# A change to a kernel

A Trainium2 kernel in raw Bass. Each change is traced through the code before it is run; then its result is given, and at the end why.

## The inputs

From the reference program:

~~~python
D_MODEL = 1024
BATCH = 1
SEQ = 256
DEPTH = 2
GRID_W = 64
CTX_LEN = 256
N_MIXERS = 4
HEAD_DIM = 64
ATTN_SCALE = HEAD_DIM ** -0.5
ROPE_THETA = 10000.0
NORM_EPS = 1e-6
Q_BLOCK = 128
N_MOD = 6
DA_HEADS = D_MODEL // (2 * HEAD_DIM)
NA_HEADS = D_MODEL // HEAD_DIM
NA_ROWS_MAX = 8
NA_COLS = 16
LRU_WIDTH = D_MODEL
LRU_BLOCK = 256
LRU_BLOCKS = LRU_WIDTH // LRU_BLOCK
LRU_CONV = 4
LRU_C = 8.0
GQA_Q_HEADS = D_MODEL // HEAD_DIM
GQA_KV_HEADS = GQA_Q_HEADS // 4
D_FF = 4 * D_MODEL
N_FOX = 6
N_DSA = 5
N_SB = 5
N_IDX_HEADS = 8
IDX_DIM = 64
TOPK_MAX = 256
N_MEM = 256
N_CA_HEADS = 4
CA_HEAD_DIM = 128
D_FF_2 = 2816
N_BRANCH = 3
HALF_STEP = 0.5
FGATE_BIAS_OFFSET = 3.0
FOX_W = N_FOX * HEAD_DIM
DSA_W = N_DSA * HEAD_DIM
SB_W = N_SB * HEAD_DIM
CA_W = N_CA_HEADS * CA_HEAD_DIM
IN_SPLITS = (3 * FOX_W, N_FOX, 3 * DSA_W, N_IDX_HEADS * IDX_DIM, IDX_DIM, N_IDX_HEADS, 3 * SB_W, N_BRANCH * D_MODEL)
_drawn_inputs = setup_inputs
def setup_inputs(seed=0):
    out = dict(first_inputs(seed))
    for name, value in second_inputs(seed + 1).items():
        if name != "x":
            out[name + "_2"] = value
    return out
def setup_inputs(seed=0):
    import zlib
    import numpy as np
    out = dict(_drawn_inputs(seed))
    spreads = {}
    factors = {'norm1_g': 6.374,
     'norm2_g': 3.005,
     'a_q_norm_g': 8.0,
     'a_k_norm_g': 8.0,
     'a_lambda_q1': 4.54,
     'a_lambda_k1': 5.833,
     'a_lambda_q2': 4.504,
     'a_lambda_k2': 5.464,
     'a_subln_g': 5.749,
     'b_q_norm_g': 8.0,
     'b_k_norm_g': 8.0,
     'b_rpb': 8.0,
     'ffn1_norm_2': 4.157,
     'mix_norm_2': 2.883,
     'b_fgate_2': 49.704,
     'ca_norm_2': 8.0,
     'mem_norm_2': 8.0,
     'ffn2_norm_2': 5.457,
     'final_norm_2': 7.895}
    for name, (base, spread) in spreads.items():
        noise = np.random.default_rng([zlib.crc32(name.encode()), seed]).standard_normal(out[name].shape)
        drawn = base * np.exp(spread * noise) if base else spread * noise
        out[name] = jnp.asarray(drawn.astype(out[name].dtype))
    for name, factor in factors.items():
        out[name] = (out[name] * factor).astype(out[name].dtype)
    return out
~~~

## The kernel

This version passes the check below. Parts that the changes do not touch are left out, as marked.

~~~python
import math
from contextlib import ExitStack
import numpy as np
import concourse.bass as bass
from concourse import mybir
F32 = mybir.dt.float32
F32R = mybir.dt.float32r
I32 = mybir.dt.int32
ALU = mybir.AluOpType
ACT = mybir.ActivationFunctionType
P = 128
D = 1024
KT = D // P
S = 256
CTX = slice(0, S)
LAT = slice(S, 2 * S)
ALL = slice(0, 2 * S)
# ... lines 18 to 58 left out
def _rows():
    n = 0
    for name, count in (("norm1", 16), ("norm2", 16), ("bmod", 96), ("ffn1", 16), ("mix", 16),
# ... lines 62 to 68 left out
def constant_pack():
    parts = []
    def put(name, a):
        full = np.zeros((P, a.shape[1]), np.float32)
        full[: a.shape[0]] = a
        CONST[name] = (sum(x.shape[1] for x in parts), a.shape[1])
# ... lines 75 to 89 left out
    put("cos", np.cos(ang.astype(np.float32)).T[pair])
    put("sin", np.sin(ang.astype(np.float32)).T[pair])
# ... lines 92 to 124 left out
        assert key not in self.where, key
# ... lines 126 to 133 left out
    def nth(self, key):
        return self.where[key] + 1
# ... lines 136 to 146 left out
def units(kind):
    if kind == "diff":
        return [(h, t, 512 if t >= 2 else 256) for h in range(DA_HEADS) for t in (2, 3, 0, 1)]
    if kind == "mem":
        return [(h, t, 256) for h in range(CA_HEADS) for t in range(2)]
    return [(h, t, P * (t + 1)) for h in range(N_FOX + N_DSA) for t in range(2)]
MASK_FROM = 3
NEAR_STEPS = [(pair, t) for pair in range(NA_HEADS // 2) for t in range(2)]
def head_norm(i, lag):
    h, rest = divmod(i - lag, 4)
    return h if rest == 0 and 0 <= h < DA_HEADS else None
def stick_step(i, lag):
    h, rest = divmod(i - lag, 2)
    return h if rest == 0 and 0 <= h < N_SB else None
# ... lines 161 to 166 stand in the diff
    if i < STICK_FROM:
        return i
    j = STICK_FROM + (i - STICK_FROM) // 2
    return j if (i - STICK_FROM) % 2 == 0 and j < LATE_GATES else None
def search_part(i):
    if i < 4:
        return 0, i, 4
    return (1, i - 4, 8) if i < STICK_FROM else None
def modulation_step(i):
    places = (0, 1, 3, 5, 6)
    n = QK_MOD + i // 8 * 5 + (places.index(i % 8) if i % 8 in places else -99)
    return n if QK_MOD <= n < LATER_MOD else None
MOD_GROUPS = ((0, FIRST_MOD), (FIRST_MOD, 16), (FIRST_MOD + 16, 16), (FIRST_MOD + 32, 8))
# ... lines 180 to 182 left out
def modulation_group(n):
    return next((g, n - first) for g, (first, count) in enumerate(MOD_GROUPS) if first <= n < first + count)
HEAD_NORM_STEPS = 4 * DA_HEADS + 9
NORMS = ([("n1", 0), ("n2", 0), ("n1", 1), ("n2", 1), ("nm",)]
         + [key for l in range(DEPTH) for key in ((("f", l, 1), "n"), ("mix", l), ("ca", l), (("f", l, 2), "n"))] + [("fin",)])
POOLED = [(("f", l, which), "n") for l in range(DEPTH) for which in (1, 2)] + [("fin",)]
OUT_SPLITS = (4 * DA_HEADS + 2, 4 * DA_HEADS + 6)
def program(nc, I, out):
    ctx = ExitStack()
    with ctx:
# ... lines 193 to 195 left out
        def over(name, shape, at, dt=F32):
            where[name] = at
            return nc.alloc_sbuf_tensor_at(name, shape, dt, offset=at)
        def place(name, shape, dt=F32):
            t = over(name, shape, here[0], dt)
            here[0] += (4 * int(np.prod(shape[1:])) + 31) // 32 * 32
# ... lines 202 to 220 left out
        con = place("con", [P, PACK.shape[1]])
# ... lines 222 to 253 left out
        def C(name):
            a, n = CONST[name]
            return con[:, a:a + n]
# ... lines 257 to 280 left out
        def own_rows(h):
            return slice(h % 2 * HEAD, h % 2 * HEAD + HEAD)
# ... lines 283 to 289 left out
        def backward(x):
            return bass.AP(tensor=x.tensor, offset=x.offset + P - 1, ap=[list(x.ap[0]), [P, x.shape[1] // P], [-1, P]])
# ... lines 292 to 311 left out
        a_full, a_free = sem("a_full"), sem("a_free")
        v_full, v_free = sem("v_full"), sem("v_free")
        A, V = Pool(pa, a_full, a_free), Pool(pv, v_full, v_free)
# ... lines 315 to 379 left out
        WHOLE = slice(0, P)
        def block_of(tiles, width, *parts, split=True):
            blocks.append((split, tiles, width, parts))
        def columns(w, c0, n, split=True):
            tiles = w.shape[0] // P
# ... lines 385 to 423 left out
        def head_out(w, heads, last=slice(0, HEAD)):
# ... lines 425 to 430 left out
        def second_weights(l):
# ... lines 432 to 455 left out
            head_out(I["w_sb_out_2"][l], N_SB, slice(HEAD, P))
# ... lines 457 to 492 left out
        def wide_queries(key, j):
            return (2 * j, 2 * j + 1) if key[0][0] == "dsa" and j < N_DSA // 2 else ()
# ... lines 495 to 500 left out
        def stick_place(h):
            if h == N_SB - 1:
                return slice(HEAD, P), O_AT["dsa"] + N_DSA // 2
            return slice(h % 2 * HEAD, h % 2 * HEAD + HEAD), O_AT["sb"] + h // 2
# ... lines 505 to 509 left out
        def put_rows(name, src):
            r, n = ROWS[name], src.shape[0]
# ... lines 512 to 516 left out
        for name, key in (("norm1", "norm1_g"), ("norm2", "norm2_g"), ("bmod", "b_mod"), ("ffn1", "ffn1_norm_2"),
                          ("mix", "mix_norm_2"), ("ca", "ca_norm_2"), ("mem", "mem_norm_2"), ("ffn2", "ffn2_norm_2"),
# ... lines 519 to 521 left out
        for name, key in (("aq", "a_q_norm_g"), ("ak", "a_k_norm_g"), ("bq", "b_q_norm_g"), ("bk", "b_k_norm_g")):
# ... lines 523 to 531 left out
        def _(pe):
            seen = Seen()
            state = {"block": 0, "raw": 0, "split": 0, "used": 0}
            def mm(o, lhsT, rhs, start, stop, full=None):
                m = nc.tensor.matmul(o, lhsT=lhsT, rhs=rhs, start=start, stop=stop)
                if full is not None:
                    m.then_inc(full, 1)
            def turn(o, x, full=None):
                m = nc.tensor.transpose(o, x, C("ident"))
                if full is not None:
# ... lines 542 to 556 left out
            def used(pool, key, block=None):
                done[state["block"] if block is None else block] = (pool.full, pool.nth(key))
            def passes(o, a, b, first, last):
                for j, (x, y) in enumerate(((a[0], b[1]), (a[1], b[0]), (a[0], b[0]))):
                    m = nc.tensor.matmul(o, lhsT=x, rhs=y, start=first and j == 0, stop=last and j == 2)
# ... lines 562 to 571 left out
            def group(pool, key, o, pairs):
# ... lines 573 to 575 left out
                for i, (a, b, ready) in enumerate(pairs):
                    if ready is not None:
# ... lines 578 to 584 left out
            def quarters(at, rows=lambda k: slice(0, P)):
                return lambda k: (quarter(HTh, at(k))[rows(k), :], quarter(HTl, at(k))[rows(k), :])
            def linear(pool, key, n0, offsets, x, N, ready=False, rows=lambda k: slice(0, P), tile_ready=lo_ready,
                       between=lambda k: None, wide=(P, P, P, P)):
                wh, wl = split_slot()
                tiles = wh.shape[1]
# ... lines 591 to 622 left out
            LAT_TOKS = [slice(S + t * P, S + (t + 1) * P) for t in range(2)]
            X_TOKS = [(X_AT, t) for t in range(2)]
            CTX_TOKS = [slice(t * P, (t + 1) * P) for t in range(2)]
            def norm(key, tcols):
                N = tcols.stop - tcols.start
                if key in POOLED:
                    group(A, key, lambda b: b[:, 0:N],
                          [(C("ones")[:, 0:P], squares(0)[:, 0:N],
                            lambda: pe.wait_ge(sum_ready, seen.more(sum_ready, KT - 2))),
                           (C("ones")[:, 0:P], squares(KT - 1)[:, 0:N],
                            lambda: pe.wait_ge(sq_ready, seen.more(sq_ready, KT)))])
                    return
                group(A, key, lambda b: b[:, 0:N],
                      [(C("ones")[:, 0:P], squares(k)[:, 0:N], lambda: pe.wait_ge(sq_ready, seen.more(sq_ready)))
# ... lines 637 to 644 left out
            def turn_rows(key, rows):
                if V.taken():
                    pe.wait_ge(v_free, V.taken())
                n = rows.shape[0]
                m = nc.tensor.transpose(V.take(key)[:, 0:n], rows, C("ident")[0:n, 0:n])
# ... lines 650 to 662 left out
            def fold_group(g):
                pe.wait_ge(mod_copied, g + 1)
                if A.taken():
                    pe.wait_ge(a_free, A.taken())
# ... lines 667 to 689 left out
            def attention(tag, kind, todo, scores, values, dv, o_rows, also=lambda i: None, behind=lambda i: None):
                for i in range(len(todo) + 3):
                    if i < len(todo):
                        for m in range(2 if kind == "diff" else 1):
                            pairs = scores(*todo[i], m)
                            if V.taken():
                                pe.wait_ge(v_free, V.taken())
                            b = V.take((tag, "S", i, m))
                            for j, (q, k, *where) in enumerate(pairs):
                                last = j == len(pairs) - 1
                                mm(b[:, where[0] if where else slice(0, todo[i][2])], q, k, j == 0, last,
                                   v_full if last else None)
                    if i:
                        behind(i - 1)
                    if 0 <= i - 2 < len(todo):
                        u = i - 2
                        n = todo[u][2] // P
                        pe.wait_ge(pn_ready, seen.more(pn_ready))
                        if A.taken():
                            pe.wait_ge(a_free, A.taken())
                        b = A.take((tag, "T", u))
                        src = Pb[:, u % 3 * 2, :]
                        for t in range(n):
                            turn(b[:, t * P:(t + 1) * P], src[:, t * P:(t + 1) * P], a_full if t == n - 1 else None)
                    if i >= 3:
                        u = i - 3
                        h, qt, nk = todo[u]
                        pe.wait_ge(a_free, A.nth((tag, "T", u)))
                        r = o_rows(h)
                        group(V, (tag, "O", u), lambda b: b[r, 0:P],
                              [(values(h, t), PT[:, u % 2, t * P:(t + 1) * P], None) for t in range(nk // P)])
                    also(i)
                behind(len(todo) + 2)
            def sub(h):
                return slice(h % 2 * HEAD, h % 2 * HEAD + HEAD)
            def plain_scores(q, k):
                return lambda h, t, n, m: [(q[sub(h), h // 2, t * P:(t + 1) * P], k[sub(h), h // 2, 0:n])]
            def near_attention(tag):
                for s in range(len(NEAR_STEPS) + 3):
# ... lines 729 to 735 left out
                    if 0 <= s - 2 < len(NEAR_STEPS):
                        for m in range(2):
                            ready = pn_ready if m else dv_ready
                            pe.wait_ge(ready, seen.more(ready))
                            if A.taken():
                                pe.wait_ge(a_free, A.taken())
# ... lines 742 to 745 left out
                    if s >= 3:
                        pair, t = NEAR_STEPS[s - 3]
                        pe.wait_ge(a_free, A.nth((tag, "T", s - 3, 1)))
# ... lines 749 to 757 left out
            def first_layer(i):
# ... lines 759 to 764 left out
                for j in range(order + 2):
# ... lines 766 to 781 left out
                    if 0 <= j - 1 < order:
                        c = tiles[j - 1][1]
                        n = c.stop - c.start
                        pe.wait_ge(a_free, A.nth(("qk", i, j - 1)))
                        group(A, ("qs", i, j - 1), lambda b: b[:, 0:n], [(C("block"), SQ[:, (j - 1) % 2, 0:n], None)])
                    if j >= order:
                        tokens_major(A, ("v", i, j - order), split_slot(), CTX_TOKS + LAT_TOKS)
                    if j >= 2 and i == 0:
                        pe.wait_ge(qn_ready, seen.more(qn_ready))
                        group(V, ("qr", i, j - 2), lambda b: b[:, 0:S], [(C("pairs"), tiles[j - 2][0][:, LAT], None)])
# ... lines 792 to 799 left out
                if i == 0:
                    pe.wait_ge(q_ready, seen.more(q_ready, order))
                    todo = units("diff")
                    pe.wait_ge(a_free, A.nth((("v", i, 3), 3)))
                    def head_sums(step_):
                        h = head_norm(step_, 8)
                        if h is not None:
                            pe.wait_ge(o_sq, seen.more(o_sq))
                            group(A, ("os", i, h), lambda b: b[:, 0:512], [(C("ones")[:, 0:P], SQ[:, h % 2, :], None)])
                        n = modulation_step(step_)
                        if n is not None:
# ... lines 811 to 813 left out
                    attention(("att", i), "diff", todo,
                              lambda h, t, n, m: [(Qa[m * HEAD:(m + 1) * HEAD, h, t * P:(t + 1) * P],
                                                   Ka[m * HEAD:(m + 1) * HEAD, h, 0:n])],
                              lambda h, t: Va[:, t, h * P:(h + 1) * P], P, lambda h: slice(0, P), behind=head_sums)
# ... lines 818 to 823 left out
                else:
                    pe.wait_ge(qn_ready, seen.more(qn_ready, order))
                    pe.wait_ge(a_free, A.nth((("v", i, 3), 3)))
                    near_attention(("att", i))
                    pe.wait_ge(v_free, V.nth((("att", i), "O", len(NEAR_STEPS) - 1)))
# ... lines 829 to 895 left out
            def rotate(tag, j, x):
                pe.wait_ge(a_free, A.nth((tag, j)))
                n = x.shape[0]
                group(V, (tag, j, "r"), lambda b: b[0:n, 0:S], [(C("halves")[0:n, 0:n], x, None)])
            def mixer(l):
                pe.wait_ge(const_late, 16)
                norm(("mix", l), LAT)
# ... lines 903 to 913 left out
                pe.wait_ge(a_free, A.nth(((("dsa", l), "qk"), 2)))
                if V.taken():
                    pe.wait_ge(v_free, V.taken())
                b = V.take(("iw", l))
                for t in range(2):
                    m = nc.tensor.transpose(b[:, t * N_IDX:(t + 1) * N_IDX], DQ[HEAD:LAST_Q, 2, t * P:(t + 1) * P],
                                            C("ident")[HEAD:LAST_Q, HEAD:LAST_Q])
                m.then_inc(v_full, 1)
                turns = rotations(l)
                def index(n):
                    for t, h in index_steps(n):
# ... lines 925 to 930 stand in the diff
                        pe.wait_ge(f_ready, seen.more(f_ready))
                        if V.taken():
                            pe.wait_ge(v_free, V.taken())
                        b = V.take(("cum", l))
# ... lines 935 to 941 stand in the diff
                for n in range(2):
                    tokens_major(A, ("sv", l, n), split_slot(), X_TOKS)
                    index(1 + n)
                pe.wait_ge(q_ready, seen.more(q_ready, len(turns) - 5))
                pe.wait_ge(ch_ready, seen.more(ch_ready))
                gate_weights = []
                def gate(j):
                    if j % 2 == 0:
                        gate_weights[:] = split_slot()
                    wh, wl = gate_weights
# ... lines 952 to 967 left out
                def mix_rows(h):
                    return slice(0, HEAD) if h == N_FOX + N_DSA - 1 else slice(0, P)
                def branch(br, columns_):
                    at, heads = ((O_AT["fox"], N_FOX), (O_AT["dsa"], N_DSA), (O_AT["sb"], N_SB))[br]
                    if br == 2:
                        rows = lambda k: slice(0, P) if k < 2 else stick_place(N_SB - 1)[0]
                        tile = lambda k: at + k if k < 2 else stick_place(N_SB - 1)[1]
                    else:
                        rows = lambda k: slice(0, P if 2 * k + 2 <= heads else HEAD)
# ... lines 977 to 979 left out
                def stick(step_):
                    h = stick_step(step_, 0)
                    if h is not None:
                        if V.taken():
                            pe.wait_ge(v_free, V.taken())
                        b = V.take(("z", l, h))
                        for t in range(2):
                            mm(b[:, t * S:(t + 1) * S], SK[sub(h), h // 2, t * P:(t + 1) * P], SQb[sub(h), h // 2, :],
                               True, True, v_full if t else None)
                    h = stick_step(step_, 4)
                    if h is not None:
                        pe.wait_ge(z_one, seen.more(z_one))
                        l1 = Z[:, h % 3, :]
                        if V.taken():
                            pe.wait_ge(v_free, V.taken())
                        b = V.take(("za", l, h))
                        mm(b[:, 0:S], C("later"), l1[:, 0:S], True, False)
                        mm(b[:, 0:S], C("ones")[:, 0:P], l1[:, S:2 * S], False, True)
                        mm(b[:, S:2 * S], C("later"), l1[:, S:2 * S], True, True, v_full)
                    h = stick_step(step_, 7)
                    if h is not None:
                        pe.wait_ge(z_att, seen.more(z_att))
                        r, c = slice(0, P), slice(h // 2 * P, h // 2 * P + P)
                        if h == N_SB - 1:
                            r, c = stick_place(h)[0], slice(h * HEAD, h * HEAD + HEAD)
                        group(V, ("zo", l, h), lambda b: b[r, 0:S],
                              [(SV[:, t, c], TMP[:, h % 2, t * S:(t + 1) * S], None) for t in range(2)])
                def behind(i):
                    if i < 2:
                        index(3 + i)
                    if gate_tile(i) is not None:
                        gate(gate_tile(i))
                pe.wait_ge(pads_ready, 1 if l == 0 else 2)
                attention(("mix", l, "att"), "mix", units("mix"), mix_scores, mix_values, HEAD,
                          mix_rows, lambda i: stick(i - STICK_FROM), behind)
                for i in range(len(units("mix")) + 3, MIX_STEPS):
                    stick(i - STICK_FROM)
# ... lines 1017 to 1025 left out
            def cross(l):
# ... lines 1027 to 1031 left out
                pe.wait_ge(a_free, A.nth((("cq", l), 1)))
                def scores(h, t, n, m):
                    if (h, t) == (2, 0):
                        pe.wait_ge(a_free, A.nth((("cq", l), 3)))
                    return [(CQ[:, h, t * P:(t + 1) * P], CK[:, h, 0:n])]
                def beside(i):
                    if i < 2:
                        tokens_major(A, ("cv", l, i), split_slot(), [(MEM_AT, t) for t in range(2)])
                    if i == 2:
                        linear(A, ("cq", l), 2, (0, P), hx, S)
                def values(h, t):
                    if t == 0:
                        pe.wait_ge(a_free, A.nth((("cv", l, h // 2), 1)))
                    return CV[:, t, h * P:(h + 1) * P]
                attention(("mem", l), "mem", units("mem"), scores, values, P, lambda h: slice(0, P), behind=beside)
                pe.wait_ge(v_free, V.nth((("mem", l), "O", len(units("mem")) - 1)))
# ... lines 1048 to 1061 left out
            for t in range(2):
                for half in range(2):
                    if A.taken():
                        pe.wait_ge(a_free, A.taken())
# ... lines 1066 to 1070 left out
        def _(act):
# ... lines 1072 to 1079 left out
            def prepare(parts=(0, 1)):
                p = prepared[0]
                if p == len(splits):
                    return
                prepared[0] += parts[-1]
                i = splits[p]
                if parts[0] == 0:
                    act.wait_ge(w_ready[i % RING], loaded(i))
                    if p >= SPLIT:
                        full, value = done[splits[p - SPLIT]]
                        act.wait_ge(full, value)
                for half in parts:
                    for rows, a, b in halves_of(i)[half]:
                        ins = nc.scalar.activation(Wh[rows, p % SPLIT, a:b], ring[rows, i % RING, a:b], ACT.Copy)
                    ins.then_inc(w_hi, 1)
# ... lines 1095 to 1114 left out
            def inverse_root(root, mean, sums, count):
                nc.scalar.activation(root, sums, ACT.Ln, bias=C("eps"), scale=1.0 / count).then_inc(log_ready, 1)
                nc.scalar.activation(mean, sums, ACT.Identity, bias=C("eps"), scale=1.0 / count)
                act.wait_ge(log_ready, seen.more(log_ready))
                nc.scalar.activation(root, root, ACT.Exp, scale=-0.5).then_inc(a_free, 1)
# ... lines 1120 to 1126 left out
            def norm(key, tcols, root, shift=None, mean=XQ[:, 0, :], split=False, layer=0, rest=False):
# ... lines 1128 to 1133 left out
                if shift is not None:
# ... lines 1135 to 1140 left out
            def copy(key, dst, src, scale=1.0, func=ACT.Copy):
                act.wait_ge(a_full, A.nth(key))
                b = A.bank(key)
                nc.scalar.activation(dst, src(b), func, scale=scale).then_inc(a_free, 1)
            def copy_group(g):
                first, count = MOD_GROUPS[g]
                act.wait_ge(mod_used, first + count)
# ... lines 1148 to 1150 left out
            def copy_folded(g):
# ... lines 1152 to 1156 left out
                nc.scalar.activation(modt[:, g % 2, 0:2 * n], b[:, 0:2 * n], ACT.Copy).then_inc(a_free, 1)
            def attention(tag, kind, todo, also=lambda i: None, after=lambda i: None):
                maps = 2 if kind == "diff" else 1
                for i in range(len(todo) + 2):
                    if i < len(todo):
                        n = todo[i][2]
                        for m in range(maps):
                            act.wait_ge(v_free, V.nth((tag, "S", i, m)))
                            nc.scalar.activation(Pb[:, i % 3 * 2 + m, 0:n], Lb[:, i % 2 * 2 + m, 0:n], ACT.Exp,
                                                 bias=nm[:, i % 2, m:m + 1], scale=-1.0,
                                                 accum_out=rs[:, i % 3, m:m + 1]).then_inc(p_ready, 1)
                    also(i)
                    if i >= 2:
                        u = i - 2
                        n = todo[u][2]
                        copy((tag, "T", u), PT[:, u % 2, 0:n], lambda b: b[:, 0:n])
                    after(i)
# ... lines 1174 to 1184 left out
            def first_layer(i):
# ... lines 1186 to 1200 left out
                for j in range(len(tiles) + 1):
# ... lines 1202 to 1204 left out
                    for t in ((0, 1) if j == 0 else (j,) if 1 < j < len(tiles) else ()):
# ... lines 1206 to 1211 left out
                        nc.scalar.activation(SQ[:, t % 2, 0:n], made, ACT.Square).then_inc(a_free, 1)
# ... lines 1213 to 1232 left out
                if i == 0:
                    todo = units("diff")
                    def head_norms(step_):
                        h = head_norm(step_, 7)
                        if h is not None:
                            act.wait_ge(v_free, V.nth((("att", i), "O", 4 * h + 3)))
                            nc.scalar.activation(SQ[:, h % 2, :], Oa[:, h, :], ACT.Square).then_inc(o_sq, 1)
                        h = head_norm(step_, 9)
                        if h is not None:
# ... lines 1242 to 1251 left out
                        if h is not None:
                            rounded(HTh[:, h, :], TMP[:, h % 2, :])
                    attention(("att", i), "diff", todo, head_norms)
# ... lines 1255 to 1257 left out
                else:
                    near_attention(("att", i))
# ... lines 1260 to 1293 left out
            def ffn(l, which):
# ... lines 1295 to 1305 left out
                if l == 0 and which == 1:
                    act.wait_ge(ang_ok, seen.more(ang_ok))
                    nc.scalar.activation(C("sin"), C("sin"), ACT.Sin).then_inc(rope_ok, 1)
                    nc.scalar.activation(C("cos"), C("cos"), ACT.Sin).then_inc(rope_ok, 1)
# ... lines 1310 to 1324 left out
            def index(l, n):
                for t, h in index_steps(n):
                    nk = P * (t + 1)
                    i = h + t * N_IDX
                    act.wait_ge(a_full, A.nth(("ix", l, t, h)))
                    b = A.bank(("ix", l, t, h))
                    if i >= 2:
                        act.wait_ge(ix_used, l * 2 * N_IDX + i - 1)
                    nc.scalar.activation(TMP[:, i % 2, 0:nk], b[:, 0:nk], ACT.Relu).then_inc(a_free, 1)
# ... lines 1334 to 1338 left out
            def section_values(key, dst, cut_, after=lambda n: None):
                n = dst.shape[2] - 256
# ... lines 1341 to 1343 left out
                after(0)
                for t in range(2):
# ... lines 1346 to 1350 left out
                    nc.scalar.activation(dst[:, t, 256:], b[:, cut_:cut_ + n], ACT.Copy).then_inc(a_free, 1)
                prepare()
                after(1)
            def section(tag, q, k):
                pairs_of((tag, "qk"), [x[:, t, :] for x, t in pair_tiles(q, k)], lambda j: SCALE if j < 3 else 1.0)
            def dsa_section(tag):
                for j, (x, t) in enumerate(pair_tiles(DQ, DK)):
                    if j == 2:
# ... lines 1359 to 1361 left out
                        nc.scalar.activation(x[HEAD:LAST_Q, t, :], b[HEAD:LAST_Q, 0:S], ACT.Copy).then_inc(a_free, 1)
# ... lines 1363 to 1366 left out
            def mixer(l):
                norm(("mix", l), LAT, RS, split=True, rest=True)
                for j in range(N_FOX):
# ... lines 1370 to 1374 left out
                    ins.then_inc(a_free, 1)
# ... lines 1376 to 1382 left out
                nc.scalar.activation(fg[:, :, :], fg[:, :, :], ACT.Ln, bias=C("ones")[:, 0:1]).then_inc(fe_ready, 1)
# ... lines 1384 to 1388 left out
                index(l, 0)
                section_values(("sv", l), SV, 256 - HEAD, lambda n: index(l, 1 + n))
                def stick(step_):
                    h = stick_step(step_, 1)
                    if h is not None:
                        act.wait_ge(v_free, V.nth(("z", l, h)))
                        e = ZL[:, h % 4, :]
                        step(nc.scalar.activation(e, Z[:, h % 3, :], ACT.Abs))
                        step(nc.scalar.activation(e, e, ACT.Exp, scale=-1.0))
                        nc.scalar.activation(e, e, ACT.Ln, bias=C("ones")[:, 0:1]).then_inc(z_log, 1)
                    h = stick_step(step_, 5)
# ... lines 1400 to 1419 stand in the diff
                    copy((("g", l), j), G[:, j, :], lambda b: b[:, 0:S], 1.0, ACT.Sigmoid)
                    if j % 2:
                        prepare()
                    if j == LATE_GATES + 1:
                        opened(KT, 2 * KT)
                opened(2 * KT, LATE_GATES)
                for _ in range(4):
                    prepare()
                for n in range(KT):
                    act.wait_ge(t_ready, seen.more(t_ready))
                    nc.scalar.activation(quarter(HTh, M_AT[n]), TMP[:, n % 2, 0:S], ACT.Copy).then_inc(m_hi, 1)
# ... lines 1431 to 1436 left out
            def cross(l):
# ... lines 1438 to 1447 left out
                def beside(i):
                    if 1 <= i < 3:
                        for t in range(2):
                            copy((("cv", l, i - 1), t), CV[:, t, (i - 1) * 256:i * 256], lambda b: b[:, 0:256])
                        prepare()
                    if i == 3:
                        queries((2, 3))
                queries((0, 1))
                attention(("mem", l), "mem", units("mem"), beside)
# ... lines 1457 to 1479 left out
        def _(dve):
# ... lines 1481 to 1489 left out
            def copy_in(key, dst, src, lo=None):
# ... lines 1491 to 1493 left out
                if lo is not None:
# ... lines 1495 to 1498 left out
            def prepare(parts=(0, 1)):
                p = prepared[0]
                if p == len(splits):
                    return
                prepared[0] += parts[-1]
                i = splits[p]
                for half in parts:
                    dve.wait_ge(w_hi, 2 * p + half + 1)
                    for rows, a, b in halves_of(i)[half]:
                        ins = v.tensor_tensor(Wl[rows, p % SPLIT, a:b], ring[rows, i % RING, a:b],
                                              Wh[rows, p % SPLIT, a:b].bitcast(F32), ALU.subtract)
                    ins.then_inc(w_split, 1)
# ... lines 1511 to 1533 left out
            def add_group(g):
                first, count = MOD_GROUPS[g]
                layer, block = divmod(first, MOD_BLOCKS)
                bias_ = ROWS["bmod"] + layer * N_MOD * KT
                dve.wait_ge(a_free, A.nth(("modt", g)))
                for j in range(2):
                    for w in range(2):
                        at, end = 2 * block + j, 2 * (block + count)
                        ins = v.tensor_tensor(MOD[:, layer, at:end:2, w],
                                              modt[:, g % 2, 2 * count * j + w:2 * count * (j + 1):2],
                                              cols[:, bias_ + at:bias_ + end:2], ALU.add)
# ... lines 1545 to 1567 left out
            def root(key, r, N, mean=XQ[:, 0, :]):
                dve.wait_ge(a_free, A.nth(key))
# ... lines 1570 to 1618 left out
            def zeros(n):
                z = C("zero")
                return bass.AP(tensor=z.tensor, offset=z.offset, ap=[list(z.ap[0]), [0, n]])
            def attention(tag, kind, todo, mask, scale, o_dst, also=lambda i: None):
                maps = 2 if kind == "diff" else 1
                for i in range(len(todo) + 3):
                    if i < len(todo):
                        n = todo[i][2]
                        for m in range(maps):
                            key = (tag, "S", i, m)
                            dve.wait_ge(v_full, V.nth(key))
                            b = V.bank(key)
                            v.tensor_tensor_reduce(Lb[:, i % 2 * 2 + m, 0:n], b[:, 0:n], mask(*todo[i]), -scale, -NEG,
                                                   ALU.add, ALU.min, nm[:, i % 2, m:m + 1]).then_inc(v_free, 1)
                    if 0 <= i - 1 < len(todo):
                        u = i - 1
                        n = todo[u][2]
                        dve.wait_ge(p_ready, seen.more(p_ready, maps))
                        step(v.reciprocal(rr[:, u % 3, 0:maps], rs[:, u % 3, 0:maps]))
                        p0 = Pb[:, u % 3 * 2, 0:n]
                        if maps == 1:
                            v.tensor_scalar(p0, p0, rr[:, u % 3, 0:1], None, ALU.mult).then_inc(pn_ready, 1)
                        else:
                            step(v.tensor_tensor(rr[:, u % 3, 1:2], rr[:, u % 3, 1:2], lamt[:, 5:6], ALU.mult))
                            step(v.tensor_scalar(p0, p0, rr[:, u % 3, 0:1], None, ALU.mult))
                            v.scalar_tensor_tensor(p0, Pb[:, u % 3 * 2 + 1, 0:n], rr[:, u % 3, 1:2], p0,
                                                   ALU.mult, ALU.add).then_inc(pn_ready, 1)
                    if i >= 3:
                        h, t, _ = todo[i - 3]
                        r, *dst = o_dst(h, t)
                        copy_in((tag, "O", i - 3), dst[0], lambda b: b[r, 0:P], *dst[1:])
                    also(i)
            def sub(h):
                return slice(h % 2 * HEAD, h % 2 * HEAD + HEAD)
            def near_attention(tag):
                for s in range(len(NEAR_STEPS) + 3):
                    if s < len(NEAR_STEPS):
# ... lines 1656 to 1658 left out
                        for m in range(2):
                            h = 2 * pair + m
                            key = (tag, "S", s, m)
                            at, first = s % 2 * 2 + m, mx[:, s % 2, m:m + 1]
                            dve.wait_ge(v_full, V.nth(key))
                            b = V.bank(key)
                            step(v.tensor_tensor_reduce(Lb[:, at, CTX], b[:, CTX], zeros(S), -1.0, -NEG,
                                                        ALU.add, ALU.min, first))
                            v.tensor_tensor_reduce(Lb[:, at, LAT], b[:, LAT], bias[h // 4][:, t, h % 4, :], -1.0, first,
# ... lines 1668 to 1679 left out
            def two_heads(at):
                def place_of(h, t):
                    r, q = sub(h), slice(t * P, (t + 1) * P)
                    return r, quarter(HTh, at + h // 2)[r, q], quarter(HTl, at + h // 2)[r, q]
                return place_of
            def rotated(x, m, key, cos, sin, wide=()):
                step(v.tensor_tensor(T1[0:m, :], x, cos[0:m, :], ALU.mult))
                dve.wait_ge(v_full, V.nth(key))
                b = V.bank(key)
                v.tensor_tensor(T2[0:m, :], b[0:m, 0:S], sin[0:m, :], ALU.mult).then_inc(v_free, 1)
                dve.wait_ge(v_free, V.nth(key))
                for h in wide:
                    ins = v.tensor_tensor(DQw[own_rows(h), h, :], T1[own_rows(h), :], T2[own_rows(h), :], ALU.add)
                if not wide:
                    ins = v.tensor_tensor(x, T1[0:m, :], T2[0:m, :], ALU.add)
                ins.then_inc(q_ready, 1)
                dve.wait_ge(q_ready, seen.more(q_ready))
            def first_layer(i):
# ... lines 1698 to 1707 left out
                else:
                    dve.wait_ge(a_free, A.nth(("n1", i)))
# ... lines 1710 to 1713 left out
                for j in range(len(tiles) + 1):
                    if j < len(tiles):
# ... lines 1716 to 1720 left out
                        dve.wait_ge(a_free, A.nth(("qs", i, j)))
# ... lines 1722 to 1725 left out
                    if i == 0 and j >= 1:
                        rotated(tiles[j - 1][0][:, LAT], P, ("qr", i, j - 1), C("cos"), C("sin"))
                for _ in range(4 if i else 2):
                    prepare()
                if i == 0:
                    todo = units("diff")
                    mixing_factor()
                    def head_norms(step_):
# ... lines 1734 to 1738 left out
                        if h is not None:
                            r = RQ[:, h % 2, :]
                            dve.wait_ge(a_free, A.nth(("os", i, h)))
# ... lines 1742 to 1745 left out
                        if h is not None:
# ... lines 1747 to 1749 left out
                    attention(("att", i), "diff", todo, lambda h, t, n: zeros(n), 1.0,
                              lambda h, t: (slice(0, P), Oa[:, h, t * P:(t + 1) * P]), head_norms)
# ... lines 1752 to 1755 left out
                else:
                    near_attention(("att", i))
# ... lines 1758 to 1761 left out
                for c in range(FF1 // P // CHUNK + 1):
# ... lines 1763 to 1766 left out
                    if c < FF1 // P // CHUNK:
                        for j in range(CHUNK):
                            key = (("up", i), c * CHUNK + j)
                            t = TMP[:, j % 2, 0:N]
                            dve.wait_ge(a_free, A.nth(key))
# ... lines 1772 to 1828 left out
            def search(t, part, parts):
                n = P * (t + 1)
                w = work[:, 0:n]
                causal = C("ncausal")[:, t * S:t * S + n]
# ... lines 1833 to 1858 left out
            def mixer(l):
                norm(("mix", l), "mix", l * KT)
# ... lines 1861 to 1864 left out
                for t in range(2):
                    dve.wait_ge(a_free, A.nth((("fv", l, 1), t)))
# ... lines 1867 to 1881 left out
                def index(n):
                    for t, h in index_steps(n):
                        i = h + t * N_IDX
                        dve.wait_ge(a_free, A.nth(("ix", l, t, h)))
                        x = TMP[:, i % 2, 0:P * (t + 1)]
                        s = score[:, t, 0:P * (t + 1)]
                        if h == 0:
                            ins = v.tensor_scalar(s, x, wix[:, t, h:h + 1], None, ALU.mult)
                        else:
                            ins = v.scalar_tensor_tensor(s, x, wix[:, t, h:h + 1], s, ALU.mult, ALU.add)
                        ins.then_inc(ix_used, 1)
                        dve.wait_ge(ix_used, seen.more(ix_used))
# ... lines 1894 to 1907 stand in the diff
                            ins = v.tensor_scalar(FK[r, h, :], cum[r, :], C("ident")[r, c:c + 1], None, ALU.mult)
                        ins.then_inc(ch_ready, 1)
                        dve.wait_ge(ch_ready, seen.more(ch_ready))
                index(0)
                for n in range(2):
                    prepare()
                    index(1 + n)
                def stick(step_):
                    h = stick_step(step_, 0)
                    if h is not None:
                        copy_in(("z", l, h), Z[:, h % 3, :], lambda b: b[:, 0:512])
                    h = stick_step(step_, 3)
                    if h is not None:
                        z, lb = Z[:, h % 3, :], ZL[:, h % 4, :]
                        dve.wait_ge(z_log, seen.more(z_log))
                        step(v.scalar_tensor_tensor(lb, z, 0.0, lb, ALU.min, ALU.subtract))
                        v.tensor_tensor(z, lb, z, ALU.subtract).then_inc(z_dif, 1)
                    h = stick_step(step_, 4)
                    if h is not None:
                        dve.wait_ge(v_full, V.nth(("za", l, h)))
                        b = V.bank(("za", l, h))
                        v.tensor_tensor(ZL[:, h % 4, :], b[:, 0:512], ZL[:, h % 4, :], ALU.add).then_inc(v_free, 1)
                    h = stick_step(step_, 7)
                    if h is not None:
                        r, j = stick_place(h)
                        hi, lo = [quarter(x, j)[r, :] for x in (HTh, HTl)]
                        copy_in(("zo", l, h), hi, lambda b: b[r, 0:S], lo)
                def beside(i):
                    if i < 2:
                        index(3 + i)
# ... lines 1938 to 1944 stand in the diff
                    return C("ncausal")[:, t * S:t * S + n] if h < N_FOX else nkeep[:, t, 0:n]
# ... lines 1946 to 1952 stand in the diff
                dve.wait_ge(a_free, A.nth((("g", l), GATE_TILES - 1)))
                for br in range(3):
                    merge(l, br)
                dve.wait_ge(m_ready, (l + 1) * KT)
                for n in range(4):
                    residual(lambda k: (("mo", l), k), 1.0, (2 * n, 2 * n + 1), 2)
                    normed_quarters(CTX, lambda k: col("mem", l * KT + k), RM[:, :], MEM_AT, memory_tiles(n))
            def cross(l):
                prepare()
                norm(("ca", l), "ca", l * KT)
                prepare()
                attention(("mem", l), "mem", units("mem"), lambda h, t, n: zeros(n), CA_SCALE,
                          lambda h, t: (slice(0, P),) + tuple(quarter(x, O_AT["mem"] + h)[:, t * P:(t + 1) * P]
# ... lines 1966 to 1970 left out
            def angles():
# ... lines 1972 to 1975 left out
                step(v.tensor_scalar(T2, T1, C("freq"), None, ALU.mult))
# ... lines 1977 to 1986 left out
                cos, sin = C("cos"), C("sin")
                step(v.tensor_scalar(cos, T2, pi / 2, None, ALU.add))
                step(v.tensor_scalar(T1, cos, pi, -2 * pi, ALU.is_gt, ALU.mult))
                step(v.tensor_tensor(cos, cos, T1, ALU.add))
                step(v.tensor_scalar(cos, cos, lim, -lim, ALU.min, ALU.max))
                v.tensor_scalar(sin, T2, lim, -lim, ALU.min, ALU.max).then_inc(ang_ok, 1)
# ... lines 1993 to 2005 left out
        def _(pool):
            def mask_columns(c, n):
                x = bias[c][:, n // 4, n % 4, :]
                nc.gpsimd.tensor_tensor(x, x, C("ncol"), ALU.add).then_inc(bias_ok, 1)
# ... lines 2010 to 2014 left out
            def context_norm():
# ... lines 2016 to 2018 left out
                pool.wait_ge(a_free, A.nth(("n1", 1)))
# ... lines 2020 to 2036 left out
            def sum_squares(key):
                at, a = NORMS.index(key) * KT, squares(0)[:, 0:S]
# ... lines 2039 to 2070 left out
            pool.wait_ge(v_free, V.nth((("att", 1), "O", len(NEAR_STEPS) - 1)))
            pool.dma_start(posi[:, :], spread(I["positions_2"], [[1, S]])).then_inc(pos_in, 16)
            pool.dma_start(memtok[:, :, :], I["mem_2"][0].rearrange("(t p) d -> p t d", p=P)).then_inc(mem_in, 16)
            for l in range(DEPTH):
# ... lines 2075 to 2082 left out
                for step_ in range(STICK_STEPS):
                    h = stick_step(step_, 3)
                    if h is not None:
                        z = Z[:, h % 3, :]
                        pool.wait_ge(z_dif, l * N_SB + h + 1)
                        nc.gpsimd.tensor_tensor(z, z, C("before"), ALU.mult).then_inc(z_one, 1)
                    h = stick_step(step_, 6)
                    if h is not None:
                        w = TMP[:, h % 2, :]
                        pool.wait_ge(z_exp, l * N_SB + h + 1)
                        nc.gpsimd.tensor_tensor(w, w, C("before"), ALU.mult).then_inc(z_att, 1)
# ... lines 2094 to 2100 left out
        def _(sp):
# ... lines 2102 to 2104 left out
            for i, (_, tiles, width, parts) in enumerate(blocks):
                if i >= RING:
                    if blocks[i - RING][0]:
                        sp.wait_ge(w_split, 2 * (splits.index(i - RING) + 1))
# ... lines 2109 to 2121 left out
            sp.wait_ge(a_free, A.nth(("out", 1, 1)))
# ... lines 2123 to 2130 left out
def kernel(**inputs):
# ... lines 2132 to 2137 left out
    for name in _INS + ["pack"]:
        a = PACK if name == "pack" else _np.ascontiguousarray(inputs[name])
        arrays[f"in_{name}_dram"] = a
        args[name] = nc.dram_tensor(f"in_{name}_dram", a.shape, _mybir.dt.from_np(a.dtype), kind="ExternalInput").ap()
# ... lines 2142 to 2145 left out
~~~

## The check

Each version is built for the chip and then run in the instruction-level simulator with its race detector on. The run must end, and the outputs must be finite and agree with the reference within bounds. A version can fail by a data race, a semaphore race, a deadlock, NaN or inf, wrong values, a read of memory that it has not written, or a refusal by the build. The simulator fills memory that was never written with NaN and refuses most reads of bytes that still belong to an earlier tile.

## Change 1, to the kernel above

~~~diff
--- before.py
+++ after.py
@@ -161,6 +161,7 @@
 STICK_STEPS = 2 * (N_SB - 1) + 8
 STICK_FROM = 2 * N_FOX
 MIX_STEPS = STICK_FROM + STICK_STEPS
+TURNS = ((0, 3), (3, 6), (6, 9), (9, 11))
 GATE_TILES = 3 * D // P
 LATE_GATES = GATE_TILES - 4
 def gate_tile(i):
@@ -925,6 +926,8 @@
                         nk = P * (t + 1)
                         group(A, ("ix", l, t, h), lambda b: b[:, 0:nk],
                               [(IQ[sub(h), h // 2, t * P:(t + 1) * P], IK[sub(h), 0, 0:nk], None)])
+                for key, n, x in turns[slice(*TURNS[0])]:
+                    rotate(key, n, x)
                 for j, offsets in enumerate(((0, P), (0, HEAD), (0, P))):
                     linear(A, (("sb", l), "qk"), 2 * j, offsets, hx, S)
                     if j == 0:
@@ -935,7 +938,7 @@
                         mm(b[:, 0:P], fgw[:, 0, :], C("upto"), True, True)
                         mm(b[:, P:S], fgw[:, 0, :], C("ones")[:, 0:P], True, False)
                         mm(b[:, P:S], fgw[:, 1, :], C("upto"), False, True, v_full)
-                    for key, n, x in turns[4 * j:4 * j + 4]:
+                    for key, n, x in turns[slice(*TURNS[j + 1])]:
                         rotate(key, n, x)
                 pe.wait_ge(q_ready, seen.more(q_ready, 5))
                 index(0)
@@ -1400,20 +1403,23 @@
                     if h is not None:
                         act.wait_ge(v_free, V.nth(("za", l, h)))
                         nc.scalar.activation(TMP[:, h % 2, :], ZL[:, h % 4, :], ACT.Exp).then_inc(z_exp, 1)
-                def beside(i):
-                    if i < 2:
-                        index(l, 3 + i)
-                    stick(i - STICK_FROM)
-                    j = gate_tile(i)
+                def gate_of(i):
+                    if 1 <= i < 3:
+                        index(l, 2 + i)
+                    j = gate_tile(i - 1) if i else None
                     if j is not None:
                         copy((("g", l), j), G[:, j, :], lambda b: b[:, 0:S])
-                        if j % 2:
-                            prepare()
+                def beside(i):
+                    stick(i - STICK_FROM)
+                    j = gate_tile(i - 1) if i else None
+                    if j is not None and j % 2:
+                        prepare()
                 def opened(a, b):
                     act.wait_ge(a_free, A.nth((("g", l), b - 1)))
                     nc.scalar.activation(G[:, a:b, :], G[:, a:b, :], ACT.Sigmoid).then_inc(g_ready, 1)
-                attention(("mix", l, "att"), "mix", units("mix"), after=beside)
-                for i in range(len(units("mix")) + 2, MIX_STEPS):
+                attention(("mix", l, "att"), "mix", units("mix"), gate_of, beside)
+                for i in range(len(units("mix")) + 2, MIX_STEPS + 1):
+                    gate_of(i)
                     beside(i)
                 opened(0, KT)
                 for j in range(LATE_GATES, GATE_TILES):
@@ -1894,14 +1900,17 @@
                 if l == 0:
                     dve.wait_ge(rope_ok, seen.more(rope_ok, 2))
                 turns = rotations(l)
+                def turned(first, end):
+                    for key, n, x in turns[first:end]:
+                        dve.wait_ge(a_free, A.nth((key, n)))
+                        rotated(x, x.shape[0], (key, n, "r"), C("cos"), C("sin"), wide_queries(key, n))
+                turned(*TURNS[0])
                 for j in range(3):
                     prepare()
                     if j == 0:
                         copy_in(("cum", l), cum, lambda b: b[:, 0:S])
                         dve.wait_ge(v_free, V.nth(("cum", l)))
-                    for key, n, x in turns[4 * j:4 * j + 4]:
-                        dve.wait_ge(a_free, A.nth((key, n)))
-                        rotated(x, x.shape[0], (key, n, "r"), C("cos"), C("sin"), wide_queries(key, n))
+                    turned(*TURNS[j + 1])
                     if j == 0:
                         for h in range(N_FOX):
                             r, c = other_rows(h), h if h % 2 else HEAD + h
@@ -1938,7 +1947,7 @@
                     if search_part(i) is not None:
                         search(*search_part(i))
                     stick(i - STICK_FROM)
-                    j = gate_tile(i - 1) if i else None
+                    j = gate_tile(i - 2) if i >= 2 else None
                     if j is not None and j % 2:
                         prepare()
                 def mix_mask(h, t, n):
@@ -1946,7 +1955,7 @@
                 def mix_place(h, t):
                     return two_heads(O_AT["fox"])(h, t) if h < N_FOX else two_heads(O_AT["dsa"])(h - N_FOX, t)
                 attention(("mix", l, "att"), "mix", units("mix"), mix_mask, 1.0, mix_place, beside)
-                for i in range(len(units("mix")) + 3, MIX_STEPS):
+                for i in range(len(units("mix")) + 3, MIX_STEPS + 1):
                     beside(i)
                 for _ in range((GATE_TILES - LATE_GATES) // 2):
                     prepare()
~~~

### Trace

**Step 1. The hunks in order.**
- Line 164: new constant `TURNS = ((0,3),(3,6),(6,9),(9,11))`.
- PE `mixer`: rotations 0 to 2 now come before the first `sb` linear. The rest come as 3..5, 6..8, 9..10 after j = 0, 1, 2. This touches pool V and `v_full`, with waits on `a_free`.
- ACT `mixer`: the single `beside`, passed as `after`, is split. `gate_of` is passed as `also` and holds the index copies (`1 <= i < 3`, `index(l, 2 + i)`) and gate copy `gate_tile(i - 1)`. `beside` keeps stick and `prepare`. The tail loop runs one step further.
- DVE `mixer`: `turned(*TURNS[0])` comes before the first `prepare`, and the later groups are regrouped. This touches T1, T2, `q_ready` and `v_free`.
- DVE `beside`: the prepare test becomes `gate_tile(i - 2)`. The tail loop is one longer.

**Step 2. Do the rotation groups cover the same list?** The old slices were 0:4, 4:8, 8:12. The new ones are 0:3, 3:6, 6:9, 9:11. PE waits for 5 and then `len(turns) - 5` `q_ready` counts. `rotations` is left out. An index part of four query tiles and one key tile, plus six `dsa` tiles, would give 11, which matches the constant. Both engines use the same table, so PE and DVE would agree in any case.

**Step 3. Is the order in pool V still the order of consumption?** PE takes `iw`, then turns 0, 1, 2, then `cum`, then turns 3, 4, 5 and so on. DVE runs turns 0, 1, 2, then `prepare`, then `copy_in(("cum", l), ...)`, then 3, 4, 5. The sequences match, provided `iw` is consumed in the omitted lines before `turns = rotations(l)`. The counts on `v_full` and `v_free` therefore name the same banks.

**Step 4. Can the early rotations starve on weights?** `rotate` needs only `a_free` for its source tile and a V bank. Its sources come from linears that PE issued before `iw`. DVE consumes `iw` before `turned(0, 3)`, if it stands where Step 3 places it, so those linears have already had their split weights. Moving DVE's `prepare` behind three rotations delays the `sb` weights but makes no cycle from the printed lines.

One memory question remains. T1 and T2 are now written before DVE has waited for `cum`, whose matmul reads `fgw`. The placement of these buffers is left out, so nothing is claimed about an overlap.

**Step 5. Gate numbering.** STICK_FROM is 12, N_SB is 5, STICK_STEPS is 16 and MIX_STEPS is 28. `gate_tile` gives 0..11 for i = 0..11, then 12 at 12, 13 at 14, and so on up to 19 at 26.

The new ACT call takes tile `gate_tile(i - 1)`, so tile 19 is copied at i = 27. The tail is `range(24, 29)`, which includes 27. `stick(28 - 12 = 16)` has to be empty: with lag 5, 11 is odd; with lag 1, 15 is odd. The largest even result wanted is 8. On DVE, tile 19 is met at i = 28, which `range(25, 29)` includes. The number of prepares is kept.

**Step 6. Order in pool A during the attention.** PE at iteration i issues scores i, then `behind(i - 1)` (index part 2 + i for i = 1, 2, then gate i - 1), then the transposes of unit i - 2.

New ACT at iteration i does Exp i, `gate_of(i)` (index part 2 + i, gate i - 1), then the copy of T(i - 2). For i = 1 this is part 3 and gate 0. For i = 2 it is part 4, gate 1, T0. The order in A agrees, so no bank is misread.

**Step 7. Does every consumer of those copies still get them in time?** The index copies have a second reader, DVE. Its printed, unchanged lines are `def beside(i): if i < 2: index(3 + i)`, and in `index`, `dve.wait_ge(a_free, A.nth(("ix", l, t, h)))`. DVE's `attention` calls `also(i)` at the end of iteration i. The first trips are run by hand.

- DVE iteration 0: reduces S0 and increments `v_free` to the nth of S0. No p and no O are due. `beside(0)` then calls `index(3)`, which waits for `a_free` at the first key of part 3.
- ACT iteration 0: waits for S0 and does Exp 0. `gate_of(0)` copies nothing, since `1 <= 0` is false and the gate is None. `beside(0)` calls `stick(-12)`, which is empty.
- ACT iteration 1: `act.wait_ge(v_free, V.nth((tag, "S", 1, 0)))`. This wait precedes `also(1)`, where `index(l, 3)` would be copied.
- PE: issues scores 1, then `behind(0)` with index part 3 and gate 0, as far as free A banks allow.

**Step 8. Can another increment meet either wait?** `v_free` for S1 comes from `v.tensor_tensor_reduce(...).then_inc(v_free, 1)` in DVE iteration 1, which follows `beside(0)` on the same queue. DVE is an in-order queue, so that reduce does not pass the waiting index step. DVE issues no other V release in between, because stick is empty at -12.

`a_free` for part 3 comes from ACT's Relu in `index(l, n)`, which stands behind the blocked Exp 1. PE cannot raise either one. The Pool stick loop needs `z_dif`, which comes only later. DVE therefore waits for ACT, and ACT waits for DVE.

**Step 9. Was this cycle absent before?** The old ACT ran `index(l, 3 + i)` in `after(0)`, before Exp 1. It needed PE's `behind(0)`, and that needed scores 1, not DVE's S1. DVE's `index(3)` was then released. The later placement in ACT is the new edge that closes the cycle.

**Step 10. Is part 3 non-empty?** `index_steps` is left out. Sixteen (t, h) pairs per layer are spread over calls 0 to 4 on all three engines. If only part 4 held steps, the same cycle would appear one trip later: DVE `beside(1)` against ACT Exp 2. Only both parts being empty would avoid it, and that would make the calls pointless.

**Step 11. Weighing.** The rotation regrouping, the gate counts and the A order close on the printed lines. An overlap of T1 or T2 with `fgw` is unseen and only possible. The DVE and ACT cycle at attention iterations 0 and 1 of layer 0's mixer holds on every schedule. The forecast is that the run stops there, with DVE on `a_free` and ACT on `v_free`.

Verdict before the run: it deadlocks (chance of passing: 3 in 100).

### Result

The version deadlocked.

~~~text
DeadlockException: Deadlock detected!
simulate(): machine quiescent with 55 timeline(s) still parked — deadlock:
  core 0 I-21894: parked on SemWait { wait: SyncWait { sync_type: semaphore, id: 103, ant_name: Some("v_free"), wait_mode: sem_ge_imm, wait_value: Some(390), wait_reg: None }, receive_overhead_ns: 8 }
  core 0 I-27153: parked on SemWait { wait: SyncWait { sync_type: semaphore, id: 101, ant_name: Some("a_free"), wait_mode: sem_ge_imm, wait_value: Some(291), wait_reg: None }, receive_overhead_ns: 7 }
  core 0 I-30473: parked on SemWait { wait: SyncWait { sync_type: semaphore, id: 158, ant_name: Some("z_dif"), wait_mode: sem_ge_imm, wait_value: Some(1), wait_reg: None }, receive_overhead_ns: 35 }
[cut]
~~~

## Trying a fix

Steps 7 to 9 found this fault. The message shows parks on `v_free` 390 and `a_free` 291, likely ACT's second Exp and DVE's `index(3)`; `z_dif` 1 is Pool waiting downstream. The list is cut. ACT's index copies must precede the next Exp.

~~~diff
--- before.py
+++ after.py
@@ -1405,10 +1405,10 @@
                         nc.scalar.activation(TMP[:, h % 2, :], ZL[:, h % 4, :], ACT.Exp).then_inc(z_exp, 1)
                 def gate_of(i):
-                    if 1 <= i < 3:
-                        index(l, 2 + i)
                     j = gate_tile(i - 1) if i else None
                     if j is not None:
                         copy((("g", l), j), G[:, j, :], lambda b: b[:, 0:S])
                 def beside(i):
+                    if i < 2:
+                        index(l, 3 + i)
                     stick(i - STICK_FROM)
                     j = gate_tile(i - 1) if i else None
~~~

ACT copies part 3 after Exp 0 and part 4 after Exp 1, so DVE's index calls finish before its next reduce. Pool A still agrees: part 3, gate 0, part 4, gate 1, T0. The gate copies and rotations keep their new places. The remaining risk is the later `prepare` on ACT and DVE, whose slack depends on the left-out `SPLIT`, and the unseen T1 and T2 placement. Both weigh less than the closed cycle. Chance of passing: 76 in 100.

The patched version passed the check.

The pass confirms that the cycle is gone and that the rotation groups and gate counts hold with it in this check; the patched version was not run on a chip. The patch cures the fault but gives up the index copies' move behind the next Exp. "ACT's index copies must precede the next Exp" holds only while DVE keeps `index(3 + i)`: calling parts 3 and 4 in DVE's iterations 1 and 2 would also break the cycle.

## Why change 1 failed

The deciding rule comes from the code and the Trainium skill's PSUM page: ScalarE and VectorE queues are strict FIFO, so nothing behind a parked wait on the same queue can release it. Before the change, `index(l, 3 + i)` in ACT's `after` protected these lines. The skill's page on debugging hangs lists unsatisfiable semaphore waits as a cause, so a chip would hang too (not run).

The trace in hindsight. The forecast of the trace was right. Step 7 decided it by walking DVE and ACT through iterations 0 and 1; steps 8 and 9 closed the cycle and showed what had kept it open. Recounted, these hold: 22 mix units, MIX_STEPS 28, gate tile 19 at i = 26, copied by ACT at 27 and tested by DVE at 28.

Steps 2, 3 and 4 rested on left-out lines (`rotations`, the use of `iw`, buffer placement), and step 10 on the unseen `index_steps`. As only the place of these calls differs between the run that deadlocked and the one that passed, part 3 or part 4 holds steps. The patched version moves only ACT's index copies and passes, which settles for this check the doubts about the rotation groups, about T1 and T2 against `fgw`, and about the slack of the later `prepare` calls.

To carry over. When work inside a software-pipelined loop is moved to a later slot on one engine, recheck every engine that consumes it: a consumer whose wait stands before its own release for the next iteration can close a cycle with the producer's new place.
